# A change to a kernel

A Trainium2 kernel in Tile for eight cores. Each change is traced through the code before it is run; then its result is given, and at the end why.

## The inputs

From the reference program:

~~~python
D_MODEL = 1024
BATCH = 1
SEQ = 256
DEPTH = 2
CTX_LEN = 256
GRID_W = 64
D_FF = 2816
GLA_HEADS = 4
GLA_DK = 128
GLA_DV = 256
GLA_KEY = GLA_HEADS * GLA_DK
GLA_VAL = GLA_HEADS * GLA_DV
GLA_GATE_RANK = 16
GLA_GATE_TEMP = 16.0
GLA_CHUNK = 64
CONV_WIDTH = 1024
MLA_HEADS = 8
MLA_Q_RANK = 512
MLA_KV_RANK = 256
MLA_NOPE = 128
MLA_ROPE = 64
MLA_V = 128
ATTN_BLOCK = 128
ROPE_THETA = 10000.0
N_BRANCH = 3
N_MOD = 9
LN_EPS = 1e-6
DEEPNORM_ALPHA = (2.0 * DEPTH) ** 0.25
DEEPNORM_BETA = (8.0 * DEPTH) ** -0.25
IN_SIZES = (GLA_KEY, GLA_KEY, GLA_VAL, GLA_VAL, GLA_GATE_RANK, GLA_GATE_RANK,
            CONV_WIDTH, CONV_WIDTH, CONV_WIDTH,
            MLA_Q_RANK, MLA_KV_RANK, MLA_ROPE,
            N_BRANCH * D_MODEL)
IN_WIDTH = GLA_KEY * 2 + GLA_VAL * 2 + GLA_GATE_RANK * 2 + CONV_WIDTH * 3 + MLA_Q_RANK + MLA_KV_RANK + MLA_ROPE + N_BRANCH * D_MODEL
kernel_name = "hybrid_gla_shortconv_mla_dit_trunk"
_drawn_inputs = setup_float32
def setup_float32(seed: int = 0) -> dict:
    key = jax.random.key(0)
    ks = jax.random.split(key, 32)
    nrm = lambda k, shape, s: jax.random.normal(k, shape, jnp.float32) * s
    d = D_MODEL
    return {
        "x": nrm(ks[0], (BATCH, SEQ, d), 1.0),
        "c": nrm(ks[1], (BATCH, d), 1.0),
        "ctx": nrm(ks[2], (BATCH, CTX_LEN, d), 1.0),
        "c_ctx": nrm(ks[3], (d,), 1.0),
        "ada_w": nrm(ks[4], (DEPTH, d, N_MOD * d), d ** -0.5),
        "ada_b": nrm(ks[5], (DEPTH, N_MOD * d), 0.01),
        "ln_w": 1.0 + nrm(ks[6], (DEPTH, 3, d), 0.01),
        "ln_b": nrm(ks[7], (DEPTH, 3, d), 0.01),
        "ffn_w13": nrm(ks[8], (DEPTH, 2, d, 2 * D_FF), d ** -0.5),
        "ffn_w2": nrm(ks[9], (DEPTH, 2, D_FF, d), D_FF ** -0.5 * DEEPNORM_BETA),
        "w_in": nrm(ks[10], (DEPTH, d, IN_WIDTH), d ** -0.5),
        "b_gate": nrm(ks[11], (DEPTH, N_BRANCH * d), 0.01),
        "gla_decay_w": nrm(ks[12], (DEPTH, 2, GLA_GATE_RANK, GLA_KEY), GLA_GATE_RANK ** -0.5),
        "gla_decay_b": nrm(ks[13], (DEPTH, 2, GLA_KEY), 0.01),
        "gla_norm": 1.0 + nrm(ks[14], (DEPTH, GLA_VAL), 0.01),
        "gla_proj": nrm(ks[15], (DEPTH, GLA_VAL, d), GLA_VAL ** -0.5),
        "conv_w": nrm(ks[16], (DEPTH, 3, CONV_WIDTH), 3 ** -0.5),
        "conv_proj": nrm(ks[17], (DEPTH, CONV_WIDTH, d), CONV_WIDTH ** -0.5),
        "mla_q_norm": 1.0 + nrm(ks[18], (DEPTH, MLA_Q_RANK), 0.01),
        "mla_w_uq": nrm(ks[19], (DEPTH, MLA_Q_RANK, MLA_HEADS * (MLA_NOPE + MLA_ROPE)), MLA_Q_RANK ** -0.5),
        "mla_kv_norm": 1.0 + nrm(ks[20], (DEPTH, MLA_KV_RANK), 0.01),
        "mla_w_ukv": nrm(ks[21], (DEPTH, MLA_KV_RANK, MLA_HEADS * (MLA_NOPE + MLA_V)), MLA_KV_RANK ** -0.5),
        "mla_proj": nrm(ks[22], (DEPTH, MLA_HEADS * MLA_V, d), (MLA_HEADS * MLA_V) ** -0.5),
        "w_out": nrm(ks[23], (DEPTH, d, d), d ** -0.5 * DEEPNORM_BETA),
    }
def setup_float32(seed=0):
    import zlib
    import numpy as np
    out = dict(_drawn_inputs(seed))
    spreads = {}
    factors = {'ada_b': 4.446,
     'b_gate': 8.0,
     'gla_decay_b': 8.0,
     'gla_norm': 8.0,
     'mla_q_norm': 8.0,
     'mla_w_uq': 2.723,
     'mla_kv_norm': 8.0}
    for name, (base, spread) in spreads.items():
        noise = np.random.default_rng([zlib.crc32(name.encode()), seed]).standard_normal(out[name].shape)
        drawn = base * np.exp(spread * noise) if base else spread * noise
        out[name] = jnp.asarray(drawn.astype(out[name].dtype))
    for name, factor in factors.items():
        out[name] = (out[name] * factor).astype(out[name].dtype)
    return out
def setup_inputs():
    return {k: jnp.asarray(v).astype(jnp.bfloat16) for k, v in setup_float32(0).items()}
~~~

## The kernel

This version passes the check below. Parts that the changes do not touch are left out, as marked.

~~~python
import numpy as np
from concourse import mybir
import concourse.bass as bass
BF = mybir.dt.bfloat16
F32 = mybir.dt.float32
F16 = mybir.dt.float16
U16 = mybir.dt.uint16
I32 = mybir.dt.int32
AF = mybir.ActivationFunctionType
OP = mybir.AluOpType
P = 128
ALL = ("core_a", "core_b", "hbm")
ALPHA = 4.0 ** 0.25
EPS = 1e-6
TOK = 256
OWN = 32
DF = 352
# ... lines 18 to 31 stand in the diff
        "gla_norm": (None, ALL),
        "gla_proj": (None, None, ALL),
        "conv_w": (None, None, ALL),
        "conv_proj": (None, None, ALL),
        "mla_w_uq": (None, None, ALL),
        "mla_w_ukv": (None, None, ALL),
        "mla_proj": (None, None, ALL),
        "w_out": (None, ALL, None),
    }
def _tables():
    i = np.arange(128)
    same = (i[:, None] // 64) == (i[None, :] // 64)
    mf = (same & (i[:, None] <= i[None, :])).astype(np.float32)
    mb = (same & (i[:, None] >= i[None, :])).astype(np.float32)
    t = np.arange(256)
    rows, cols = t // 64, t % 64
    inv = (10000.0 ** (-np.arange(16, dtype=np.float32) / 16)).astype(np.float32)
    tab = np.zeros((128, 256), np.float32)
    for base, pos in ((0, rows), (32, cols)):
# ... lines 51 to 55 left out
    eye = np.eye(128, dtype=np.float32)
    perm = np.concatenate([np.arange(16, 32), np.arange(0, 16), np.arange(48, 64), np.arange(32, 48)])
    rp = np.zeros((128, 128), np.float32)
    rp[:64, :64] = np.eye(64)
    rp[perm, 64 + np.arange(64)] = 1.0
    jj = np.tile(np.eye(64, dtype=np.float32), (2, 2))
    return np.concatenate([eye, mf, mb, tab, rp, jj], axis=1)
def _selectors():
    s = np.zeros((8, 128, 8), np.float32)
    for r in range(8):
        for q in range(8):
            if q // 2 == r // 2:
                s[r, :, q] = 1.0 / 256
    return s
class Kernel:
    def __init__(self, tc, ins, out):
        self.tc, self.nc, self.ins, self.out = tc, tc.nc, ins, out
        self.flip = 0
    def ps(self, dt=F32):
        return self.pp.tile([P, 512 if dt == F32 else 1024], dt, name="ps", tag="ps", bufs=8)
    def wk(self, shape, dt, tag, bufs=2):
        for key, (names, n) in SHARED_TAGS.items():
            if tag in names:
                return self.wp.tile(shape, dt, name=tag, tag=key, bufs=n)
        return self.wp.tile(shape, dt, name=tag, tag=tag, bufs=bufs)
    def mm(self, out, lhsT, rhs, start, stop):
        return self.nc.tensor.matmul(out, lhsT=lhsT, rhs=rhs, start=start, stop=stop, skip_group_check=True)
    def evac(self, out, in_):
        self.flip ^= 1
        if self.flip:
            self.nc.scalar.copy(out, in_)
        else:
            self.nc.vector.tensor_copy(out, in_)
    def send(self, dst, src, pattern, form):
        sem = self.sems.pop(0)
        inc = self.cc.remote_dma_broadcast_einops(dst, src, remote_sem=sem, **{form: pattern})
        self.cc.wait_inc(sem, 16, acquire=[self.sync_ap.get(id(dst), dst)])
    def allgather(self, dst, src):
        self.send(dst, src, "R p f -> S p R f", "repeat")
    def run(self):
        tc, nc, ins = self.tc, self.nc, self.ins
        self.sync_ap = {}
        with tc.sbuf_pool(name="consts", bufs=1) as cp, tc.sbuf_pool(name="weights", bufs=1) as wtp, \
                tc.sbuf_pool(name="work", bufs=2) as wp, tc.psum_pool(name="psum", bufs=8) as pp, tc.tile_pool(name="dram", bufs=1, space=bass.MemoryType.DRAM) as dp:
            self.cp, self.wtp, self.wp, self.pp = cp, wtp, wp, pp
            self.hall = [cp.tile([P, 8, 256], F16, name=f"hall{g}") for g in range(2)]
            self.yr = [cp.tile([P, 8, 256], F16, name=f"yr{g}") for g in range(2)]
# ... lines 103 to 132 stand in the diff
                self.ln_stage(l, 0, g)
            self.load_ffn(l, 1)
# ... lines 135 to 137 left out
            if last:
                self.ln_stage(l, 1, 0)
# ... lines 140 to 194 stand in the diff
        self.glr = []
        for g in range(2):
            t = cp.tile([33, 256], F16, name=f"glr{g}")
            nc.gpsimd.memset(t[32:33, :], 1.0)
            self.glr.append(t)
# ... lines 200 to 203 left out
        for l in range(2):
            t = cp.tile([33, 256], BF, name=f"dw{l}")
            nc.gpsimd.memset(t[:], 0.0)
            for d in range(2):
# ... lines 208 to 235 stand in the diff
            nc.sync.dma_start(out=stg2[b + 6:b + 7, :], in_=ins["gla_norm"][l:l + 1, :])
            nc.sync.dma_start(out=stg2[b + 7:b + 11, :], in_=ins["mla_q_norm"][l].rearrange("(k p) -> k p", p=P))
            nc.sync.dma_start(out=stg2[b + 11:b + 13, :], in_=ins["mla_kv_norm"][l].rearrange("(k p) -> k p", p=P))
        ps = self.ps(BF)
        nc.tensor.transpose(ps[:, 0:26], stg2[:], self.eye[0:26, 0:26])
# ... lines 241 to 312 stand in the diff
        w13 = []
        for h in range(2):
# ... lines 315 to 325 stand in the diff
    def load_mixer(self, l):
        nc, ins, pid = self.nc, self.ins, self.pid
        src = ins["w_in"][l].rearrange("(k p) c -> p k c", p=P)
        hq = (pid // 2) * 128
        segs = {"lat": 6176, "q": hq, "k": hq + 512, "v": pid * 128 + 1024, "r": pid * 128 + 2048,
                "glr": 3072, "z7": pid * 128 + 4128, "z8": pid * 128 + 5152, "z6": pid * 128 + 3104,
                "g0": pid * 128 + 7008, "g1": pid * 128 + 8032, "g2": pid * 128 + 9056}
        w = {}
        def load(s):
# ... lines 335 to 348 stand in the diff
        for s in ("r", "z7", "z8", "z6", "g0", "g1", "g2"):
# ... lines 350 to 415 stand in the diff
        w13, w2 = self.wff[l, i]
        h = self.h[g]
        hid = self.wk([P, 3, 256], F16, "hid")
        for m, rows in enumerate(FF_ROWS):
            ps = self.ps()
            for j in range(2):
                for k in range(8):
# ... lines 423 to 432 stand in the diff
        yr = self.yr[g]
        def bc(v):
            return v.unsqueeze(2).to_broadcast([P, 8, OWN])
        ps = self.ps()
# ... lines 437 to 448 stand in the diff
        mean, ex2 = st[:, 0:32], st[:, 32:64]
# ... lines 450 to 467 stand in the diff
            for k in range(8):
                nc.tensor.transpose(pt[0:OWN, k * 128:(k + 1) * 128], zb[:, k, :], self.eye16[:])
            o = self.wk([OWN, 1024], BF, "outtok", 1)
            nc.vector.tensor_copy(o[:], pt[0:OWN, :])
            self.send(self.fin[:], o[:], "R p f -> S (R p) f", "repeat")
# ... lines 473 to 479 stand in the diff
            nc.vector.tensor_tensor(out=hf[:], in0=hm[:], in1=bc(B1[:, :, g]), op=OP.add)
            nc.scalar.copy(hl[:, 0], hf[:])
            nc.vector.tensor_tensor(out=hl[:, 1], in0=hf[:], in1=hl[:, 0], op=OP.subtract)
        else:
            nc.vector.tensor_tensor(out=hl[:, 0], in0=hm[:], in1=bc(B1[:, :, g]), op=OP.add)
        self.allgather(self.hall[g][:], hl[:, 0].rearrange("p k t -> p (k t)"))
        if s == 0:
            self.latents(l, g, hl)
        hall = self.hall[g]
        self.h[g] = lambda k: hall[:, :, k * OWN:(k + 1) * OWN]
# ... lines 490 to 496 stand in the diff
        nc, w = self.nc, self.wmix[l]
        ps = self.ps()
        for m in range(7):
            mc = 64 if m == 6 else 128
            for k in range(8):
                self.mm(ps[0:mc, m * 64:m * 64 + 64].rearrange("p (s t) -> p s t", s=2), w["lat"][:, k, m * 128:m * 128 + mc], hl[:, :, k, :], k == 0, k == 7)
        lt = self.wk([P, 7, OWN], F32, "l_lt")
        lo = self.wk([P, 7, OWN], F32, "l_t")
        pv = ps[:, 0:448].rearrange("p (m s t) -> p m s t", m=7, s=2)
        nc.scalar.copy(lo[:, 0:6], pv[:, 0:6, 1, :])
# ... lines 507 to 523 stand in the diff
            kc = self.wk([P, OWN], F32, "l_kc")
            nc.vector.tensor_tensor(out=kc[:], in0=rk[:, 0:OWN], in1=self.rown[:], op=OP.mult)
# ... lines 526 to 535 stand in the diff
        self.allgather(self.lat[g][:], ln[:].rearrange("p m s t -> p (m s t)"))
    def project(self, out, w, g):
        h = self.h[g]
        for k in range(8):
            self.mm(out, w[:, k, :], h(k), k == 0, k == 7)
# ... lines 541 to 553 left out
    def gla(self, l, g, full):
# ... lines 555 to 581 left out
        bc = self.ps()
# ... lines 583 to 656 left out
        sq = self.wk([P, 256], BF, "g_sq")
        nc.scalar.activation(sq[:], po[:, 0:256], AF.Square)
        on = self.wk([P, 256], F32, "g_on")
        nc.vector.tensor_scalar(on[:], po[:, 0:256], self.vec2[:, l, 6:7], None, op0=OP.mult)
        ss = self.ps()
        for a in range(2):
            self.mm(ss[:, a:a + 1], sq[:, a * 128:(a + 1) * 128], self.onecol[:], True, True)
        row = self.wk([P, 2], F32, "g_row")
        nc.vector.tensor_copy(row[:], ss[:, 0:2])
        self.allgather(self.stat[l][g][:], row[:])
# ... lines 667 to 676 stand in the diff
            d = self.wk([P, 128], F16, "diag", 4)
            self.nc.vector.tensor_scalar(d[:], self.eye16[:], cols[:, i:i + 1], None, op0=OP.mult)
            self.mm(out[:, i * 128:(i + 1) * 128], self.ones[1][:], d[:], True, True)
    def gla_finish(self, l, g, u):
        nc = self.nc
        pick = self.wk([P, 8, 2], F32, "g_pick")
# ... lines 683 to 691 stand in the diff
        nc.vector.tensor_tensor(out=ub[:], in0=u[:], in1=rs[:, 0:256], op=OP.mult)
        self.allgather(self.br[g][0][:], ub[:])
    def conv(self, l, g):
        nc, w = self.nc, self.wmix[l]
        ps = self.ps()
        self.project(ps[:, 0:256], w["z7"], g)
        self.project(ps[:, 256:512], w["z8"], g)
        z7 = self.wk([P, 256], F32, "c_z7")
# ... lines 700 to 707 left out
        nc.vector.scalar_tensor_tensor(out=t[:], in0=pad[:, 2:258], scalar=self.vec2[:, l, 2:3], in1=t[:], op0=OP.mult, op1=OP.add)
        cb = self.wk([P, 256], F16, "c_cb")
        nc.vector.tensor_tensor(out=cb[:], in0=p6[:, 0:256], in1=t[:], op=OP.mult)
        self.allgather(self.br[g][1][:], cb[:])
    def gates(self, l, g):
        nc, w = self.nc, self.wmix[l]
        sig = self.wk([P, 3, 256], F16, "gateS")
        for j in range(3):
# ... lines 716 to 723 stand in the diff
        self.nc.vector.tensor_tensor(out=lo, in0=src, in1=hi, op=OP.subtract)
    def mla(self, l, g, full):
        nc, w = self.nc, self.wmix[l]
        lat = self.lat[g][:].rearrange("p r (m s t) -> p m s r t", m=7, s=2)
        if g == 1:
            self.kn = self.wk([P, 2, 2, 256], F16, "m_kn", 1)
            self.vv = self.wk([P, 4, 128], F16, "m_vv", 1)
# ... lines 731 to 737 left out
        ps = self.ps()
# ... lines 739 to 768 left out
        for a in range(2):
# ... lines 770 to 779 left out
            nm = self.wk([P, 1], F32, "m_nm")
# ... lines 781 to 795 left out
    def merge(self, l, g, E):
        nc, w = self.nc, self.wmix[l]
        acc = None
        mb = self.wk([P, 256], F16, "mg_mb")
        for n, j in enumerate((1, 0, 2)):
            ps = self.ps()
            for k in range(8):
                self.mm(ps[:, 0:256], w["p%d" % j][:, k, :], self.br[g][j][:, k, :], k == 0, k == 7)
            t = self.wk([P, 256], F32, "mg_t%d" % n)
            nc.vector.tensor_tensor(out=t[:], in0=ps[:, 0:256], in1=E[:, j, :], op=OP.mult)
# ... lines 806 to 811 stand in the diff
~~~

## The check

Each version is built for the chip and then run in the instruction-level simulator with its race detector on. The run must end, and the outputs must be finite and agree with the reference within bounds. A version can fail by a data race, a semaphore race, a deadlock, NaN or inf, wrong values, a read of memory that it has not written, or a refusal by the build. The simulator fills memory that was never written with NaN and refuses most reads of bytes that still belong to an earlier tile. Tile gives a tile its slot at its first write; tiles of one tag take their slots in the order in which the code first writes them, while other ready work may be reordered; a deadlock over slots is found when the kernel is built. The race detector takes semaphore waits and drains, with what follows from them, as order. Queue order serves between TensorE's matmuls and transposes, except in the row-tile case below; on another engine it does not order a compute instruction's write after an earlier compute instruction's read, whatever the distance. It also counts as data races, when nothing orders them, two engines on one PSUM bank and 32-partition quadrant, reads included; two matmuls from different row tiles of one tiling mode into one bank and quadrant; and two Pool instructions in which different Q7 cores both read or both write the same 16 partitions, the cores being counted from each operand's start partition. Most reads of SBUF or PSUM bytes last written under another tensor's name are refused, padding included.

## Change 1, to the kernel above

~~~diff
--- before.py
+++ after.py
@@ -18,14 +18,13 @@
 CORES = [list(range(8))]
 FF_ROWS = (128, 128, 96)
 SHARED_TAGS = {
-    "f1": ("ffe ffu ln_t1 ln_xc ln_xh ln_hm ln_z ln_hf g_on g_e g_us c_z7 c_t mg_t0 mg_t1 mg_t2 gE m_qc l_lt l_t".split(), 8),
+    "f1": ("ffe ffu ln_t1 ln_xc ln_xw ln_hm ln_z ln_hf g_on g_e g_us c_z7 c_t mg_t0 mg_t1 mg_t2 gE m_qc l_lt l_t".split(), 8),
     "f2": ("g_ab g_gd g_en g_eb g_ke g_qe outtok ln_rq".split(), 6),
     "b1": ("g_vt g_v g_sq c_cb g_ub m_ob mg_mb ln_zb m_vt".split(), 6),
     "b2": ("g_qh g_kd g_kdt m_pr m_pts m_qn m_qr ln_hl".split(), 6),
 }
 def input_shard_spec():
     return {
-        "ada_w": (None, None, ALL),
         "ffn_w2": (None, None, ALL, None),
         "gla_decay_w": (None, None, None, ("core_a", "core_b")),
         "gla_decay_b": (None, None, ("core_a", "core_b")),
@@ -103,30 +102,30 @@
             self.lat = [cp.tile([P, 8, 448], F16, name=f"lat{g}") for g in range(2)]
             self.br = [[cp.tile([P, 8, 256], F16, name=f"br{j}_{g}") for j in range(3)] for g in range(2)]
             self.stat = [[cp.tile([P, 8, 2], F32, name=f"stat{g}") for g in range(2)]] * 2
-            self.mall = [cp.tile([P, 8, 18], F32, name=f"mall{l}") for l in range(2)]
+            self.mall = [cp.tile([P, 8, n], F32, name=f"mall{i}") for i, n in enumerate((4, 14, 18))]
             self.fin = dp.tile([8 * OWN, 1024], BF, name="fin")
             shared = self.hall + self.yr + self.lat + self.br[0] + self.br[1] + self.stat[0] + self.mall + [self.fin]
-            nc.scalar.preload_act_table_set("exp_and_others")
+            nc.scalar.preload_act_table_set("natural_log_exp_and_others")
             with tc.collective(replica_groups=CORES, shared_outs=[t[:] for t in shared], sems=52) as cc:
                 self.cc = cc
                 self.sems = list(cc.sems)
                 self.body()
     def body(self):
+        self.loads = []
+        self.paced = False
         self.setup()
-        self.load_ada(0)
+        self.modulate_first()
         self.load_ffn(0, 0)
-        self.first_tokens()
-        self.mods(0)
-        self.load_mixer(0)
-        self.load_ada(1)
-        self.mods(1)
-        self.stage_vectors()
-        self.modulate_first()
+        self.load_mods(1, 0)
+        self.setup_rest()
+        self.mods(1, 0)
+        self.stage_vector(0, 0)
+        self.stage_vector(0, 1)
+        self.paced = True
         for l in range(2):
             last = l == 1
-            if l == 1:
-                self.load_ffn(1, 0)
-                self.load_mixer(1)
+            if l == 0:
+                self.load_mixer(0)
             for g in (1, 0):
                 self.ffn(l, 0, g)
             for g in (1, 0):
@@ -140,55 +139,126 @@
                 self.ffn(l, 1, 0)
                 self.ln_stage(l, 2, 0, final=True)
             else:
+                self.load_mods(2, 1)
+                self.mods(2, 1)
+                self.stage_vector(0, 2)
+                self.stage_vector(1, 0)
+                self.stage_vector(1, 1)
+                self.stage_vector(1, 2)
                 for g in (1, 0):
                     self.ln_stage(l, 1, g)
+                self.load_ffn(1, 0)
+                self.load_mixer(1)
                 for g in (1, 0):
                     self.ffn(l, 1, g)
                 for g in (1, 0):
                     self.ln_stage(l, 2, g)
+    def load(self, out, in_):
+        d = self.nc.sync.dma_start(out=out, in_=in_)
+        if self.paced and len(self.loads) >= 3:
+            self.tc.add_manual_dep(d.ins, self.loads[-3].ins.name,
+                                   mybir.DependencyInfo(mybir.DependencyClass.Sync, mybir.DependencyReason.DATA), reason="pace loads")
+        self.loads.append(d)
     def setup(self):
         nc, cp, ins = self.nc, self.cp, self.ins
-        self.pid = nc.sync.partition_id()
-        pid = self.pid
         tab = nc.inline_tensor(_tables(), name="tables")
-        sel = nc.inline_tensor(_selectors(), name="selectors")
-        ct = self.wk([P, 896], F32, "ys", 2)
-        nc.sync.dma_start(out=ct[:], in_=tab[:, :])
-        self.sel = cp.tile([P, 8], F32, name="sel")
-        nc.sync.dma_start(out=self.sel[:], in_=sel[bass.ds(pid, 1), :, :].rearrange("a b c -> (a b) c"))
         cst = cp.tile([16, P], BF, name="cst")
         nc.sync.dma_start(out=cst[0:8, :], in_=ins["c"][0, :].rearrange("(k p) -> k p", p=P))
         nc.sync.dma_start(out=cst[8:16, :], in_=ins["c_ctx"][:].rearrange("(k p) -> k p", p=P))
+        ct = self.wk([P, 896], F32, "ys", 2)
+        nc.sync.dma_start(out=ct[:, 0:128], in_=tab[:, 0:128])
+        self.pid = nc.sync.partition_id()
+        pid = self.pid
+        self.load_mods(0, 0)
+        raw = {}
+        for g in (1, 0):
+            src = ins["x" if g == 0 else "ctx"][0]
+            raw[g] = self.br[g][0][:].bitcast(BF).rearrange("p a b -> p (a b)").rearrange("p (a b) -> p a b", a=2)
+            nc.sync.dma_start(out=raw[g], in_=src.rearrange("(a p) f -> p a f", p=P))
+        nc.sync.dma_start(out=ct[:, 128:896], in_=tab[:, 128:896])
+        self.ct, self.tab = ct, tab
         self.eye = cp.tile([P, P], BF, name="eye")
         nc.vector.tensor_copy(self.eye[:], ct[:, 0:128])
-        self.maskf = cp.tile([P, P], U16, name="maskf")
-        self.maskb = cp.tile([P, P], U16, name="maskb")
-        nc.vector.tensor_copy(self.maskf[:], ct[:, 128:256])
-        nc.vector.tensor_copy(self.maskb[:], ct[:, 256:384])
-        self.tri = cp.tile([P, 2, P], F32, name="tri")
-        nc.vector.tensor_scalar(self.tri[:].rearrange("p a b -> p (a b)"), ct[:, 128:384], 1.0 / 16, None, op0=OP.mult)
-        rtab = cp.tile([P, 256], F32, name="rtab")
-        nc.vector.tensor_copy(rtab[:], ct[:, 384:640])
-        self.rtab = rtab[:]
-        self.rp = cp.tile([P, P], F32, name="rp")
-        nc.vector.tensor_copy(self.rp[:], ct[:, 640:768])
-        self.jj = cp.tile([P, P], F32, name="jj")
-        nc.vector.tensor_copy(self.jj[:], ct[:, 768:896])
         self.eye16 = cp.tile([P, P], F16, name="eye16")
         nc.vector.tensor_copy(self.eye16[:], ct[:, 0:128])
-        self.rown = cp.tile([P, OWN], F32, name="rown")
-        nc.sync.dma_start(out=self.rown[:], in_=tab[:, bass.ds(pid * OWN + 384, OWN)])
         self.ones = {}
-        for n, dt in ((1024, F32), (512, F32), (256, F32), (1, F16)):
+        for n, val, dt in ((1024, 1.0 / 1024, BF), (512, 0.5, F16), (256, 1.0, F16), (1, 1.0, F16)):
             t = cp.tile([P, P], dt, name=f"ones{n}")
-            nc.vector.memset(t[:], 1.0 / n)
+            nc.gpsimd.memset(t[:], val)
             self.ones[n] = t
         self.onecol = cp.tile([P, 1], F16, name="onecol")
-        nc.vector.memset(self.onecol[:], 1.0)
+        nc.gpsimd.memset(self.onecol[:], 1.0)
         self.eps = cp.tile([P, 1], F32, name="eps")
         nc.vector.memset(self.eps[:], EPS)
         self.one = cp.tile([P, 1], F32, name="one")
         nc.vector.memset(self.one[:], 1.0)
+        ps = self.ps(BF)
+        nc.tensor.transpose(ps[:, 0:16], cst[:], self.eye[0:16, 0:16])
+        e = cp.tile([P, 16], F32, name="sct_e")
+        s32 = cp.tile([P, 16], F32, name="sct_s")
+        self.sigmoid(e[:], ps[:, 0:16], e[:])
+        nc.vector.tensor_tensor(out=s32[:], in0=ps[:, 0:16], in1=e[:], op=OP.mult)
+        self.sct = cp.tile([P, 2, 16], BF, name="sct")
+        nc.vector.tensor_copy(self.sct[:, 0, :], s32[:])
+        nc.vector.tensor_tensor(out=self.sct[:, 1, :], in0=s32[:], in1=self.sct[:, 0, :], op=OP.subtract)
+        self.vec, self.vecA = [], []
+        self.load_vec(0)
+        self.mod = [cp.tile([P, 72, 2], F32, name=f"mod{l}") for l in range(2)]
+        self.mods(0, 0)
+        for g in (1, 0):
+            xt = self.hall[g]
+            for hf in range(2):
+                ps = self.ps(BF)
+                for k in range(4):
+                    for a in range(2):
+                        nc.tensor.transpose(ps[:, k * 256 + a * 128:k * 256 + a * 128 + 128],
+                                            raw[g][:, a, (4 * hf + k) * 128:(4 * hf + k + 1) * 128], self.eye[:])
+                self.evac(xt[:, 4 * hf:4 * hf + 4, :].rearrange("p a b -> p (a b)"), ps[:])
+    def load_vec(self, l):
+        nc, cp, ins = self.nc, self.cp, self.ins
+        stg = cp.tile([120, P], BF, name=f"stg{l}")
+        nc.sync.dma_start(out=stg[0:72, :], in_=ins["ada_b"][l].rearrange("(k p) -> k p", p=P))
+        nc.sync.dma_start(out=stg[72:96, :], in_=ins["ln_w"][l].rearrange("s (k p) -> (s k) p", p=P))
+        nc.sync.dma_start(out=stg[96:120, :], in_=ins["ln_b"][l].rearrange("s (k p) -> (s k) p", p=P))
+        ps = self.ps(BF)
+        nc.tensor.transpose(ps[:, 0:120], stg[:], self.eye[0:120, 0:120])
+        v = cp.tile([P, 120], F32, name=f"vec{l}")
+        nc.vector.tensor_copy(v[:], ps[:, 0:120])
+        self.vec.append(v)
+        va = cp.tile([P, 48], F32, name=f"vecA{l}")
+        nc.gpsimd.tensor_scalar(va[:], v[:, 72:120], ALPHA, None, op0=OP.mult)
+        self.vecA.append(va)
+    def setup_rest(self):
+        nc, cp, ins, pid, ct, tab = self.nc, self.cp, self.ins, self.pid, self.ct, self.tab
+        sel = nc.inline_tensor(_selectors(), name="selectors")
+        self.xr = [None, None]
+        for g in (1, 0):
+            src = ins["x" if g == 0 else "ctx"][0]
+            o = self.br[g][1][:].bitcast(BF)[0:OWN, 0:4, :].rearrange("p a b -> p (a b)")
+            nc.sync.dma_start(out=o, in_=src[bass.ds(pid * OWN, OWN), :])
+            ps = self.ps(BF)
+            for k in range(8):
+                nc.tensor.transpose(ps[:, k * OWN:(k + 1) * OWN], o[:, k * 128:(k + 1) * 128], self.eye[0:OWN, 0:OWN])
+            xr = self.wk([P, 8, OWN], F32, f"xr{g}", 1)
+            nc.vector.tensor_scalar(xr[:].rearrange("p a b -> p (a b)"), ps[:, 0:256], ALPHA, None, op0=OP.mult)
+            self.xr[g] = xr
+        self.sel = cp.tile([P, 8], F32, name="sel")
+        nc.sync.dma_start(out=self.sel[:], in_=sel[bass.ds(pid, 1), :, :].rearrange("a b c -> (a b) c"))
+        self.maskf = cp.tile([P, P], U16, name="maskf")
+        self.maskb = cp.tile([P, P], U16, name="maskb")
+        nc.gpsimd.tensor_copy(self.maskf[:], ct[:, 128:256])
+        nc.gpsimd.tensor_copy(self.maskb[:], ct[:, 256:384])
+        self.tri = cp.tile([P, 2, P], F32, name="tri")
+        nc.gpsimd.tensor_scalar(self.tri[:].rearrange("p a b -> p (a b)"), ct[:, 128:384], 1.0 / 16, None, op0=OP.mult)
+        rtab = cp.tile([P, 256], F32, name="rtab")
+        nc.gpsimd.tensor_copy(rtab[:], ct[:, 384:640])
+        self.rtab = rtab[:]
+        self.rp = cp.tile([P, P], F32, name="rp")
+        nc.gpsimd.tensor_copy(self.rp[:], ct[:, 640:768])
+        self.jj = cp.tile([P, P], F32, name="jj")
+        nc.gpsimd.tensor_copy(self.jj[:], ct[:, 768:896])
+        self.rown = cp.tile([P, OWN], F32, name="rown")
+        nc.sync.dma_start(out=self.rown[:], in_=tab[:, bass.ds(pid * OWN + 384, OWN)])
         t = cp.tile([P, 2, 2, P], F16, name="at")
         nc.gpsimd.memset(t[:], 0.0)
         self.at = [t, t]
@@ -208,28 +278,9 @@
                 nc.sync.dma_start(out=t[16 * d:16 * d + 16, 128 * d:128 * d + 128], in_=ins["gla_decay_w"][l, d])
             nc.sync.dma_start(out=t[32:33, :], in_=ins["gla_decay_b"][l].rearrange("a b -> (a b)").unsqueeze(0))
             self.dw.append(t)
-        ps = self.ps(BF)
-        nc.tensor.transpose(ps[:, 0:16], cst[:], self.eye[0:16, 0:16])
-        e = cp.tile([P, 16], F32, name="sct_e")
-        s32 = cp.tile([P, 16], F32, name="sct_s")
-        nc.scalar.activation(e[:], ps[:, 0:16], AF.Tanh, scale=0.5)
-        nc.vector.tensor_scalar(s32[:], ps[:, 0:16], 0.5, None, op0=OP.mult)
-        self.sct = cp.tile([P, 2, 16], BF, name="sct")
-        self.silu2(s32[:], e[:], s32[:])
-        nc.vector.tensor_copy(self.sct[:, 0, :], s32[:])
-        nc.vector.tensor_tensor(out=self.sct[:, 1, :], in0=s32[:], in1=self.sct[:, 0, :], op=OP.subtract)
-        self.vec = []
+        self.load_vec(1)
         stg2 = cp.tile([26, P], BF, name="stg2")
         for l in range(2):
-            stg = cp.tile([120, P], BF, name=f"stg{l}")
-            nc.sync.dma_start(out=stg[0:72, :], in_=ins["ada_b"][l].rearrange("(k p) -> k p", p=P))
-            nc.sync.dma_start(out=stg[72:96, :], in_=ins["ln_w"][l].rearrange("s (k p) -> (s k) p", p=P))
-            nc.sync.dma_start(out=stg[96:120, :], in_=ins["ln_b"][l].rearrange("s (k p) -> (s k) p", p=P))
-            ps = self.ps(BF)
-            nc.tensor.transpose(ps[:, 0:120], stg[:], self.eye[0:120, 0:120])
-            v = cp.tile([P, 120], F32, name=f"vec{l}")
-            nc.vector.tensor_copy(v[:], ps[:, 0:120])
-            self.vec.append(v)
             b = 13 * l
             nc.sync.dma_start(out=stg2[b:b + 3, :], in_=ins["conv_w"][l])
             nc.sync.dma_start(out=stg2[b + 3:b + 6, :], in_=ins["b_gate"][l].rearrange("(j c) -> j c", j=3)[:, bass.ds(pid * 128, 128)])
@@ -241,72 +292,78 @@
         self.vec2 = cp.tile([P, 2, 13], F32, name="vec2")
         nc.vector.tensor_copy(self.vec2[:].rearrange("p a b -> p (a b)"), ps[:, 0:26])
         self.nbg = cp.tile([P, 2, 3], F32, name="nbg")
-        nc.vector.tensor_scalar(self.nbg[:], self.vec2[:, :, 3:6], 0.5, None, op0=OP.mult)
-    def silu2(self, out, th, num):
-        self.nc.vector.scalar_tensor_tensor(out=out, in0=th, scalar=1.0, in1=num, op0=OP.add, op1=OP.mult)
-    def rsqrt(self, y, v, tag):
+        nc.vector.tensor_scalar(self.nbg[:], self.vec2[:, :, 3:6], -1.0, None, op0=OP.mult)
+    def sigmoid(self, out, in_, tmp, bias=0.0):
         nc = self.nc
-        shape = list(v.shape)
-        a = self.wk(shape, F32, tag + "_a")
-        b = self.wk(shape, F32, tag + "_b")
-        nc.vector.tensor_scalar(a[:].bitcast(I32), v.bitcast(I32), 1, None, op0=OP.logical_shift_right)
-        nc.vector.tensor_scalar(y.bitcast(I32), a[:].bitcast(I32), -1.0, float(0x5F3759DF), op0=OP.mult, op1=OP.add)
-        for _ in range(3):
-            nc.vector.tensor_tensor(out=a[:], in0=y, in1=y, op=OP.mult)
-            nc.vector.scalar_tensor_tensor(out=b[:], in0=a[:], scalar=-0.5, in1=v, op0=OP.mult, op1=OP.mult)
-            nc.vector.scalar_tensor_tensor(out=y, in0=b[:], scalar=1.5, in1=y, op0=OP.add, op1=OP.mult)
-    def load_ada(self, l):
+        n = in_.shape[0]
+        nc.scalar.activation(tmp, in_, AF.Exp, scale=-1.0, bias=bias)
+        nc.scalar.activation(tmp, tmp, AF.Ln, bias=self.one[0:n])
+        nc.scalar.activation(out, tmp, AF.Exp, scale=-1.0)
+    def rsqrt(self, out, in_, tmp):
+        nc = self.nc
+        nc.scalar.activation(tmp, in_, AF.Ln, bias=self.eps[:])
+        nc.scalar.activation(out, tmp, AF.Exp, scale=-0.5)
+    MODS = ((0, 2, 0), (0, 7, 2048), (1, 9, 0))
+    def load_mods(self, i, l):
+        nc, (_, n, base) = self.nc, self.MODS[i]
+        src = self.ins["ada_w"][l].rearrange("(k p) c -> k p c", p=P)
         self.ada = []
-        src = self.ins["ada_w"][l].rearrange("(k p) c -> k p c", p=P)
+        if i == 0:
+            t = self.yr[0][:].bitcast(BF)
+            self.load(t, src[:, :, bass.ds(self.pid * 256, 256)].rearrange("k p c -> p k c"))
+            self.ada = [t[:, k, :] for k in range(8)]
+            return
         for k in range(8):
             t = self.wtp.tile([P, 1152], BF, name="ada", tag="ada", bufs=2)
-            self.nc.sync.dma_start(out=t[:], in_=src[k])
+            self.load(t[:, 0:n * 128], src[k][:, bass.ds(self.pid * (n * 128) + base, n * 128)])
             self.ada.append(t)
-    def mods(self, l):
-        nc = self.nc
-        ps = self.ps()
+    def mods(self, i, l):
+        nc, (_, n, base) = self.nc, self.MODS[i]
         sct = self.sct[:].rearrange("p s (j k) -> p k s j", j=2)
         acc = self.wk([P, 9, 2, 2], F32, "modacc")
-        accf = acc[:].rearrange("p a b c -> p (a b c)")
-        for k in range(8):
+        accf = acc[:].rearrange("p a b c -> p (a b c)")[:, 0:4 * n]
+        if i == 0:
             ps = self.ps()
-            for c in range(9):
-                self.mm(ps[:, 4 * c:4 * c + 4].rearrange("p (s j) -> p s j", s=2), self.ada[k][:, c * 128:(c + 1) * 128], sct[:, k, :, :], True, True)
-            if k == 0:
-                nc.vector.tensor_copy(accf, ps[:, 0:36])
-            else:
-                nc.vector.tensor_tensor(out=accf, in0=ps[:, 0:36], in1=accf, op=OP.add)
-        m = self.cp.tile([P, 18], F32, name=f"modsrc{l}")
-        nc.vector.tensor_tensor(out=m[:].rearrange("p (c j) -> p c j", j=2), in0=acc[:, :, 0, :], in1=acc[:, :, 1, :], op=OP.add)
-        self.allgather(self.mall[l][:], m[:])
-        md = self.cp.tile([P, 72, 2], F32, name=f"mod{l}")
-        nc.vector.tensor_tensor(out=md[:], in0=self.mall[l][:].rearrange("p r (c j) -> p (r c) j", j=2),
-                                in1=self.vec[l][:, 0:72].unsqueeze(2).to_broadcast([P, 72, 2]), op=OP.add)
-        if l == 0:
-            self.mod = []
-        self.mod.append(md)
+            for c in range(n):
+                for k in range(8):
+                    self.mm(ps[:, 4 * c:4 * c + 4].rearrange("p (s j) -> p s j", s=2), self.ada[k][:, c * 128:(c + 1) * 128], sct[:, k, :, :], k == 0, k == 7)
+            nc.vector.tensor_copy(accf, ps[:, 0:4 * n])
+        else:
+            for k in range(8):
+                ps = self.ps()
+                for c in range(n):
+                    self.mm(ps[:, 4 * c:4 * c + 4].rearrange("p (s j) -> p s j", s=2), self.ada[k][:, c * 128:(c + 1) * 128], sct[:, k, :, :], True, True)
+                if k == 0:
+                    nc.vector.tensor_copy(accf, ps[:, 0:4 * n])
+                else:
+                    nc.vector.tensor_tensor(out=accf, in0=ps[:, 0:4 * n], in1=accf, op=OP.add)
+        m = self.cp.tile([P, 2 * n], F32, name=f"modsrc{i}")
+        nc.vector.tensor_tensor(out=m[:].rearrange("p (c j) -> p c j", j=2), in0=acc[:, 0:n, 0, :], in1=acc[:, 0:n, 1, :], op=OP.add)
+        self.allgather(self.mall[i][:], m[:])
+        c0 = base // 128
+        nc.vector.tensor_tensor(out=self.mod[l][:, c0:c0 + 8 * n], in0=self.mall[i][:].rearrange("p r (c j) -> p (r c) j", j=2),
+                                in1=self.vec[l][:, c0:c0 + 8 * n].unsqueeze(2).to_broadcast([P, 8 * n, 2]), op=OP.add)
     def modv(self, l, m):
         return self.mod[l][:, 8 * m:8 * m + 8, :]
-    def stage_vectors(self):
+    def stage_vector(self, l, s):
         nc, cp = self.nc, self.cp
-        self.sv = {}
-        for l in range(2):
-            for s in range(3):
-                lw = self.vec[l][:, 72 + 8 * s:80 + 8 * s].unsqueeze(2).to_broadcast([P, 8, 2])
-                lb = self.vec[l][:, 96 + 8 * s:104 + 8 * s].unsqueeze(2).to_broadcast([P, 8, 2])
-                G = cp.tile([P, 8, 2], F32, name=f"G{l}{s}")
-                nc.vector.tensor_scalar(G[:], self.modv(l, 3 * s + 2), 1.0 if s == 1 else 0.5, None, op0=OP.mult)
-                W1 = B1 = None
-                if not (l == 1 and s == 2):
-                    nl, nm = (l, 3 * s + 3) if s < 2 else (l + 1, 0)
-                    W1 = cp.tile([P, 8, 2], F32, name=f"W1{l}{s}")
-                    B1 = cp.tile([P, 8, 2], F32, name=f"B1{l}{s}")
-                    t = self.wk([P, 8, 2], F32, "svt")
-                    nc.vector.tensor_scalar(t[:], self.modv(nl, nm + 1), 1.0, None, op0=OP.add)
-                    nc.vector.tensor_tensor(out=W1[:], in0=t[:], in1=lw, op=OP.mult)
-                    nc.vector.tensor_tensor(out=t[:], in0=t[:], in1=lb, op=OP.mult)
-                    nc.vector.tensor_tensor(out=B1[:], in0=t[:], in1=self.modv(nl, nm), op=OP.add)
-                self.sv[l, s] = (G, W1, B1)
+        if (l, s) == (0, 0):
+            self.sv = {}
+        lw = self.vec[l][:, 72 + 8 * s:80 + 8 * s].unsqueeze(2).to_broadcast([P, 8, 2])
+        lb = self.vec[l][:, 96 + 8 * s:104 + 8 * s].unsqueeze(2).to_broadcast([P, 8, 2])
+        G = cp.tile([P, 8, 2], F32, name=f"G{l}{s}")
+        nc.vector.tensor_scalar(G[:], self.modv(l, 3 * s + 2), 1.0 if s == 1 else 0.5, None, op0=OP.mult)
+        W1 = B1 = None
+        if not (l == 1 and s == 2):
+            nl, nm = (l, 3 * s + 3) if s < 2 else (l + 1, 0)
+            W1 = cp.tile([P, 8, 2], F32, name=f"W1{l}{s}")
+            B1 = cp.tile([P, 8, 2], F32, name=f"B1{l}{s}")
+            t = self.wk([P, 8, 2], F32, "svt")
+            nc.vector.tensor_scalar(t[:], self.modv(nl, nm + 1), 1.0, None, op0=OP.add)
+            nc.vector.tensor_tensor(out=W1[:], in0=t[:], in1=lw, op=OP.mult)
+            nc.vector.tensor_tensor(out=t[:], in0=t[:], in1=lb, op=OP.mult)
+            nc.vector.tensor_tensor(out=B1[:], in0=t[:], in1=self.modv(nl, nm), op=OP.add)
+        self.sv[l, s] = (G, W1, B1)
     def load_ffn(self, l, i):
         nc = self.nc
         src = self.ins["ffn_w13"][l, i].rearrange("(k p) c -> p k c", p=P)
@@ -315,11 +372,11 @@
             t = self.wtp.tile([P, 4, 2, DF], BF, name="w13", tag="w13", bufs=3)
             w13.append(t)
             for j in range(2):
-                nc.sync.dma_start(out=t[:, :, j, :], in_=src[:, 4 * h:4 * h + 4, bass.ds(self.pid * DF + 2816 * j, DF)])
+                self.load(t[:, :, j, :], src[:, 4 * h:4 * h + 4, bass.ds(self.pid * DF + 2816 * j, DF)])
         w2 = self.wtp.tile([P, 3, 1024], BF, name="w2", tag="w2", bufs=2)
         s2 = self.ins["ffn_w2"][l, i]
-        nc.sync.dma_start(out=w2[:, 0:2, :], in_=s2[0:256, :].rearrange("(k p) c -> p k c", p=P))
-        nc.sync.dma_start(out=w2[0:96, 2, :], in_=s2[256:352, :])
+        self.load(w2[:, 0:2, :], s2[0:256, :].rearrange("(k p) c -> p k c", p=P))
+        self.load(w2[0:96, 2, :], s2[256:352, :])
         if i == 0 and l == 0:
             self.wff = {}
         self.wff[l, i] = (w13, w2)
@@ -335,14 +392,14 @@
             n = {"glr": 32, "lat": 832}.get(s, 128)
             t = self.wtp.tile([P, 8, n], BF, name="wi_" + s, tag="wi_" + s, bufs=1)
             o = segs[s]
-            nc.sync.dma_start(out=t[:], in_=src[:, :, o:o + n] if isinstance(o, int) else src[:, :, bass.ds(o, n)])
+            self.load(t[:], src[:, :, o:o + n] if isinstance(o, int) else src[:, :, bass.ds(o, n)])
             w[s] = t
         for s in ("lat", "glr", "q", "k", "v"):
             load(s)
         wq = self.wtp.tile([P, 4, 256], BF, name="wq", tag="wq", bufs=1)
-        nc.sync.dma_start(out=wq[:, :, 0:192], in_=ins["mla_w_uq"][l].rearrange("(k p) c -> p k c", p=P))
+        self.load(wq[:, :, 0:192], ins["mla_w_uq"][l].rearrange("(k p) c -> p k c", p=P))
         wkv = self.wtp.tile([P, 2, 256], BF, name="wkv", tag="wkv", bufs=1)
-        nc.sync.dma_start(out=wkv[:], in_=ins["mla_w_ukv"][l].rearrange("(k p) c -> p k c", p=P))
+        self.load(wkv[:], ins["mla_w_ukv"][l].rearrange("(k p) c -> p k c", p=P))
         for b, o in ((0, 16), (16, 0), (32, 48), (48, 32)):
             nc.gpsimd.tensor_copy(wq[:, :, 192 + b:208 + b], wq[:, :, 128 + o:144 + o])
         w["uq"], w["ukv"] = wq, wkv
@@ -350,66 +407,43 @@
             load(s)
         for n, key in enumerate(("gla_proj", "conv_proj", "mla_proj")):
             t = self.wtp.tile([P, 8, 128], BF, name="proj%d" % n, tag="proj%d" % n, bufs=1)
-            nc.sync.dma_start(out=t[:], in_=ins[key][l].rearrange("(k p) c -> p k c", p=P))
+            self.load(t[:], ins[key][l].rearrange("(k p) c -> p k c", p=P))
             w["p%d" % n] = t
         t = self.wtp.tile([P, 1024], BF, name="wout", tag="wout", bufs=1)
-        nc.sync.dma_start(out=t[:], in_=ins["w_out"][l])
+        self.load(t[:], ins["w_out"][l])
         w["out"] = t
         if l == 0:
             self.wmix = {}
         self.wmix[l] = w
-    def first_tokens(self):
-        nc = self.nc
-        self.xr = [None, None]
-        self.xtps = {}
-        raw = {}
-        for g in (1, 0):
-            src = self.ins["x" if g == 0 else "ctx"][0]
-            t = self.br[g][0][:].bitcast(BF).rearrange("p a b -> p (a b)").rearrange("p (a b) -> p a b", a=2)
-            nc.sync.dma_start(out=t, in_=src.rearrange("(a p) f -> p a f", p=P))
-            raw[g] = t
-        for g in (1, 0):
-            src = self.ins["x" if g == 0 else "ctx"][0]
-            o = self.br[g][1][:].bitcast(BF)[0:OWN, 0:4, :].rearrange("p a b -> p (a b)")
-            nc.sync.dma_start(out=o, in_=src[bass.ds(self.pid * OWN, OWN), :])
-            xt = self.hall[g]
-            for hf in range(2):
-                ps = self.ps(BF)
-                for k in range(4):
-                    for a in range(2):
-                        nc.tensor.transpose(ps[:, k * 256 + a * 128:k * 256 + a * 128 + 128],
-                                            raw[g][:, a, (4 * hf + k) * 128:(4 * hf + k + 1) * 128], self.eye[:])
-                self.evac(xt[:, 4 * hf:4 * hf + 4, :].rearrange("p a b -> p (a b)"), ps[:])
-            self.xtps[g] = xt
-            ps = self.ps(BF)
-            for k in range(8):
-                nc.tensor.transpose(ps[:, k * OWN:(k + 1) * OWN], o[:, k * 128:(k + 1) * 128], self.eye[0:OWN, 0:OWN])
-            xr = self.wk([P, 8, OWN], F32, f"xr{g}", 1)
-            nc.vector.tensor_copy(xr[:].rearrange("p a b -> p (a b)"), ps[:, 0:256])
-            self.xr[g] = xr
     def modulate_first(self):
         nc = self.nc
         sc1 = self.cp.tile([P, 8, 2], F32, name="sc1")
         nc.vector.tensor_scalar(sc1[:], self.modv(0, 1), 1.0, None, op0=OP.add)
         self.h = [None, None]
         for g in (1, 0):
-            xt = self.xtps[g]
+            xt = self.hall[g]
             for k in range(8):
                 if k % 2:
                     nc.scalar.activation(xt[:, k, :], xt[:, k, :], AF.Identity, scale=sc1[:, k, g:g + 1], bias=self.mod[0][:, k, g:g + 1])
                 else:
                     nc.vector.tensor_scalar(xt[:, k, :], xt[:, k, :], sc1[:, k, g:g + 1], self.mod[0][:, k, g:g + 1], op0=OP.mult, op1=OP.add)
             self.h[g] = (lambda xt: lambda k: xt[:, k, :])(xt)
-    def partial_out(self, g, lhs, rhs):
+    def partial_out(self, l, s, g, lhs, rhs):
         nc = self.nc
+        G = self.sv[l, s][0]
         ys = self.wk([P, 8, 8, OWN], F16, "ys", 2)
-        for c2 in range(4):
-            ps = self.ps()
-            for c in range(2):
-                n = len(rhs)
-                for q in range(n):
-                    self.mm(ps[:, c * 256:c * 256 + 256], lhs(q, 2 * c2 + c), rhs[q], q == 0, q == n - 1)
-            self.evac(ys[:, :, 2 * c2:2 * c2 + 2, :].rearrange("p s c t -> p c s t"), ps[:].rearrange("p (c s t) -> p c s t", c=2, s=8))
+        n = len(rhs)
+        for c in range(8):
+            if c % 2 == 0:
+                ps = self.ps()
+            o = ps[:, (c % 2) * 256:(c % 2) * 256 + 256]
+            for q in range(n):
+                self.mm(o, lhs(q, c), rhs[q], q == 0, q == n - 1)
+            dst, src = ys[:, :, c, :], o.rearrange("p (s t) -> p s t", s=8)
+            if c % 2:
+                nc.scalar.activation(dst, src, AF.Copy, scale=G[:, c, g:g + 1])
+            else:
+                nc.vector.tensor_scalar(dst, src, G[:, c, g:g + 1], None, op0=OP.mult)
         self.send(self.yr[g][:], ys[:].rearrange("p s c t -> p s (c t)"), "R p S f -> S p R f", "rearrange")
     def ffn(self, l, i, g):
         nc = self.nc
@@ -423,10 +457,10 @@
                     self.mm(ps[0:rows, j * 256:j * 256 + 256], w13[k // 4][:, k % 4, j, m * 128:m * 128 + rows], h(k), k == 0, k == 7)
             e = self.wk([P, 256], F32, "ffe")
             u = self.wk([P, 256], F32, "ffu")
-            nc.scalar.activation(e[0:rows], ps[0:rows, 0:256], AF.Tanh, scale=0.5)
-            self.silu2(u[0:rows], e[0:rows], ps[0:rows, 0:256])
-            nc.vector.scalar_tensor_tensor(out=hid[0:rows, m, :], in0=u[0:rows], scalar=0.5, in1=ps[0:rows, 256:512], op0=OP.mult, op1=OP.mult)
-        self.partial_out(g, lambda q, c: w2[0:FF_ROWS[q], q, c * 128:(c + 1) * 128], [hid[0:FF_ROWS[q], q, :] for q in range(3)])
+            self.sigmoid(e[0:rows], ps[0:rows, 0:256], e[0:rows])
+            nc.vector.tensor_tensor(out=u[0:rows], in0=ps[0:rows, 0:256], in1=e[0:rows], op=OP.mult)
+            nc.vector.tensor_tensor(out=hid[0:rows, m, :], in0=ps[0:rows, 256:512], in1=u[0:rows], op=OP.mult)
+        self.partial_out(l, 2 * i, g, lambda q, c: w2[0:FF_ROWS[q], q, c * 128:(c + 1) * 128], [hid[0:FF_ROWS[q], q, :] for q in range(3)])
     def ln_stage(self, l, s, g, final=False):
         nc = self.nc
         G, W1, B1 = self.sv[l, s]
@@ -437,12 +471,11 @@
         for R in range(8):
             self.mm(ps[:, 0:256], self.eye16[:], yr[:, R, :], R == 0, R == 7)
         y = ps[:, 0:256].rearrange("p (k t) -> p k t", k=8)
-        t1 = self.wk([P, 8, OWN], F32, "ln_t1")
-        nc.vector.tensor_tensor(out=t1[:], in0=y, in1=bc(G[:, :, g]), op=OP.mult)
-        rq = self.wk([P, 2, 8, OWN], F32, "ln_rq")
-        r = rq[:, 0]
-        nc.vector.scalar_tensor_tensor(out=r, in0=self.xr[g][:], scalar=ALPHA, in1=t1[:], op0=OP.mult, op1=OP.add)
-        nc.scalar.activation(rq[:, 1], r, AF.Square)
+        r = self.wk([P, 8, OWN], F32, "ln_t1")
+        nc.vector.tensor_tensor(out=r[:], in0=y, in1=self.xr[g][:], op=OP.add)
+        rq = self.wk([P, 2, 8, OWN], BF, "ln_rq")
+        nc.scalar.copy(rq[:, 0], r[:])
+        nc.vector.tensor_tensor(out=rq[:, 1], in0=r[:], in1=r[:], op=OP.mult)
         st = self.ps()
         for k in range(8):
             self.mm(st[:, 0:64].rearrange("p (a t) -> p a t", a=2), self.ones[1024][:], rq[:, :, k, :], k == 0, k == 7)
@@ -450,18 +483,20 @@
         m2 = self.wk([P, OWN], F32, "ln_m2")
         nc.scalar.activation(m2[:], mean, AF.Square)
         var = self.wk([P, OWN], F32, "ln_var")
-        nc.vector.scalar_tensor_tensor(out=var[:], in0=ex2, scalar=EPS, in1=m2[:], op0=OP.add, op1=OP.subtract)
+        nc.vector.tensor_tensor(out=var[:], in0=ex2, in1=m2[:], op=OP.subtract)
+        nc.vector.tensor_scalar(var[:], var[:], 0.0, None, op0=OP.max)
         rstd = self.wk([P, OWN], F32, "ln_rstd")
-        self.rsqrt(rstd[:], var[:], "ln_nw")
+        self.rsqrt(rstd[:], var[:], rstd[:])
+        rb = rstd[:].unsqueeze(1).to_broadcast([P, 8, OWN])
         xc = self.wk([P, 8, OWN], F32, "ln_xc")
-        nc.vector.tensor_tensor(out=xc[:], in0=r, in1=mean.unsqueeze(1).to_broadcast([P, 8, OWN]), op=OP.subtract)
-        xh = self.wk([P, 8, OWN], F32, "ln_xh")
-        nc.vector.tensor_tensor(out=xh[:], in0=xc[:], in1=rstd[:].unsqueeze(1).to_broadcast([P, 8, OWN]), op=OP.mult)
-        lw = bc(self.vec[l][:, 72 + 8 * s:80 + 8 * s])
-        lb = bc(self.vec[l][:, 96 + 8 * s:104 + 8 * s])
+        nc.vector.tensor_tensor(out=xc[:], in0=r[:], in1=mean.unsqueeze(1).to_broadcast([P, 8, OWN]), op=OP.subtract)
+        lw = bc((self.vec if final else self.vecA)[l][:, (72 if final else 0) + 8 * s:(80 if final else 8) + 8 * s])
+        lb = bc((self.vec if final else self.vecA)[l][:, (96 if final else 24) + 8 * s:(104 if final else 32) + 8 * s])
+        xw = self.wk([P, 8, OWN], F32, "ln_xw")
+        nc.vector.tensor_tensor(out=xw[:], in0=xc[:], in1=lw if final else bc(W1[:, :, g]), op=OP.mult)
         if final:
             z = self.wk([P, 8, OWN], F32, "ln_z")
-            nc.vector.tensor_tensor(out=z[:], in0=xh[:], in1=lw, op=OP.mult)
+            nc.vector.tensor_tensor(out=z[:], in0=xw[:], in1=rb, op=OP.mult)
             zb = self.wk([P, 8, OWN], F16, "ln_zb")
             nc.vector.tensor_tensor(out=zb[:], in0=z[:], in1=lb, op=OP.add)
             pt = self.ps(F16)
@@ -473,7 +508,7 @@
             nc.sync.dma_start(out=self.out[0], in_=self.fin[:])
             return
         hm = self.wk([P, 8, OWN], F32, "ln_hm")
-        nc.vector.tensor_tensor(out=hm[:], in0=xh[:], in1=bc(W1[:, :, g]), op=OP.mult)
+        nc.vector.tensor_tensor(out=hm[:], in0=xw[:], in1=rb, op=OP.mult)
         hl = self.wk([P, 2, 8, OWN], F16, "ln_hl")
         if s == 0:
             hf = self.wk([P, 8, OWN], F32, "ln_hf")
@@ -490,7 +525,8 @@
         if l == 1 and g == 1:
             return
         xr = self.wk([P, 8, OWN], F32, f"xr{g}", 1)
-        nc.gpsimd.tensor_tensor(out=xr[:], in0=xh[:], in1=lw, op=OP.mult)
+        nc.gpsimd.tensor_tensor(out=xr[:], in0=xc[:], in1=rb, op=OP.mult)
+        nc.gpsimd.tensor_tensor(out=xr[:], in0=xr[:], in1=lw, op=OP.mult)
         nc.gpsimd.tensor_tensor(out=xr[:], in0=xr[:], in1=lb, op=OP.add)
         self.xr[g] = xr
     def latents(self, l, g, hl):
@@ -507,17 +543,17 @@
         nc.scalar.copy(lo[0:64, 6], pv[0:64, 6, 1, :])
         nc.vector.tensor_tensor(out=lt[:, 0:6], in0=pv[:, 0:6, 0, :], in1=lo[:, 0:6], op=OP.add)
         nc.vector.tensor_tensor(out=lt[0:64, 6], in0=pv[0:64, 6, 0, :], in1=lo[0:64, 6], op=OP.add)
-        sq = self.wk([P, 6, OWN], F32, "l_t")
-        nc.scalar.activation(sq[:], lt[:, 0:6], AF.Square)
+        sq = self.wk([P, 6, OWN], F16, "l_sq")
+        nc.scalar.activation(sq[:], lt[:, 0:6], AF.Square, scale=1.0 / 16)
         st = self.ps()
         for k in range(6):
             if k < 4:
                 self.mm(st[:, 0:32], self.ones[512][:], sq[:, k, :], k == 0, k == 3)
             else:
                 self.mm(st[:, 32:64], self.ones[256][:], sq[:, k, :], k == 4, k == 5)
-        v = self.wk([P, 64], F32, "l_v")
         rs = self.wk([P, 64], F32, "l_rs")
-        nc.vector.tensor_scalar(v[:], st[:, 0:64], EPS, None, op0=OP.add)
+        self.rsqrt(rs[:], st[:, 0:64], rs[:])
+        nc.vector.tensor_tensor(out=lt[:, 0:6], in0=lt[:, 0:6], in1=self.vec2[:, l, 7:13].unsqueeze(2).to_broadcast([P, 6, OWN]), op=OP.mult)
         rk = self.ps()
         self.mm(rk[:, 0:OWN], (self.jj if g == 1 else self.rp)[0:64, :], lt[0:64, 6], True, True)
         if g == 0:
@@ -526,10 +562,8 @@
             rk = self.ps()
             self.mm(rk[:, 0:OWN], self.jj[:], kc[:], True, True)
         nc.vector.tensor_copy(lt[:, 6], rk[:, 0:OWN])
-        self.rsqrt(rs[:], v[:], "l_nw")
         for i, (a, b) in enumerate(((0, 4), (4, 6))):
             nc.vector.tensor_tensor(out=lt[:, a:b], in0=lt[:, a:b], in1=rs[:, 32 * i:32 * i + 32].unsqueeze(1).to_broadcast([P, b - a, OWN]), op=OP.mult)
-        nc.vector.tensor_tensor(out=lt[:, 0:6], in0=lt[:, 0:6], in1=self.vec2[:, l, 7:13].unsqueeze(2).to_broadcast([P, 6, OWN]), op=OP.mult)
         ln = self.wk([P, 7, 2, OWN], F16, "l_ln")
         nc.scalar.copy(ln[:, :, 0, :], lt[:])
         nc.vector.tensor_tensor(out=ln[:, :, 1, :], in0=lt[:], in1=ln[:, :, 0, :], op=OP.subtract)
@@ -667,10 +701,10 @@
         rp = self.ps()
         self.project(rp[:, 0:256], w["r"], g)
         e = self.wk([P, 256], F32, "g_e")
-        nc.scalar.activation(e[:], rp[:, 0:256], AF.Tanh, scale=0.5)
+        self.sigmoid(e[:], rp[:, 0:256], e[:])
         u = self.wk([P, 256], F32, "g_us")
-        self.silu2(u[:], e[:], rp[:, 0:256])
-        nc.vector.scalar_tensor_tensor(out=u[:], in0=u[:], scalar=0.5, in1=on[:], op0=OP.mult, op1=OP.mult)
+        nc.vector.tensor_tensor(out=u[:], in0=rp[:, 0:256], in1=e[:], op=OP.mult)
+        nc.vector.tensor_tensor(out=u[:], in0=u[:], in1=on[:], op=OP.mult)
         return u
     def spread(self, out, cols):
         for i in range(cols.shape[1]):
@@ -683,9 +717,8 @@
         nc.vector.tensor_tensor(out=pick[:], in0=self.stat[l][g][:], in1=self.sel[:].unsqueeze(2).to_broadcast([P, 8, 2]), op=OP.mult)
         ms = self.wk([P, 2], F32, "g_ms")
         nc.vector.reduce_sum(ms[:], pick[:].rearrange("p r a -> p a r"), axis=mybir.AxisListType.X)
-        nc.vector.tensor_scalar(ms[:], ms[:], EPS, None, op0=OP.add)
         rsc = self.wk([P, 2], F32, "g_rsc")
-        self.rsqrt(rsc[:], ms[:], "g_nw")
+        self.rsqrt(rsc[:], ms[:], rsc[:])
         rs = self.ps()
         self.spread(rs[:, 0:256], rsc[:])
         ub = self.wk([P, 256], F16, "g_ub")
@@ -716,8 +749,7 @@
             ps = self.ps()
             self.project(ps[:, 0:256], w["g%d" % j], g)
             e = self.wk([P, 256], F32, "gE")
-            nc.scalar.activation(e[:], ps[:, 0:256], AF.Tanh, scale=0.5, bias=self.nbg[:, l, j:j + 1])
-            nc.vector.tensor_scalar(sig[:, j, :], e[:], 0.5, 0.5, op0=OP.mult, op1=OP.add)
+            self.sigmoid(sig[:, j, :], ps[:, 0:256], e[:], bias=self.nbg[:, l, j:j + 1])
         return sig
     def split(self, hi, lo, src):
         self.nc.scalar.copy(hi, src)
@@ -806,6 +838,6 @@
             if acc is not None:
                 nc.vector.tensor_tensor(out=mb[:] if n == 2 else t[:], in0=t[:], in1=acc, op=OP.add)
             acc = t[:]
-        self.partial_out(g, lambda q, c: w["out"][:, c * 128:(c + 1) * 128], [mb[:]])
+        self.partial_out(l, 1, g, lambda q, c: w["out"][:, c * 128:(c + 1) * 128], [mb[:]])
 def kernel(tc, ins, outs):
     Kernel(tc, ins, outs[0]).run()
~~~

### Trace

1. The diff in order.
- SHARED_TAGS: `ln_xh` becomes `ln_xw` in "f1". The ada_w shard entry goes.
- run: `mall` becomes three tiles of 4, 14 and 18 columns, and the activation set changes.
- body: a new order, with modulation work in three pieces.
- `load`: pacing through a manual dependency.
- setup and setup_rest: staging in `yr[0]`, constants moved to gpsimd, new `vecA`.
- sigmoid and rsqrt use Exp and Ln.
- load_mods, mods and stage_vector are rewritten.
- partial_out scales by G, and ffn follows.
- ln_stage uses bf16 statistics and a prescaled `xr`.
- latents gets an F16 `l_sq`; gla, gla_finish, gates and merge follow.

2. Columns of ada_w. With the shard entry gone the array is full, 9216 wide.
- Piece 0 reads `pid * 256`, width 256: core 0 takes 0..255, core 7 takes 1792..2047.
- Piece 1 reads `pid * 896 + 2048`: core 0 starts at 2048, core 7 ends at 2048+7168 = 9216.
- Piece 2 reads `pid * 1152` for layer 1, ending at 9216.
- Gathered as `p r (c j) -> p (r c) j`, piece 0 gives mod columns 0..15 and piece 1 gives 16..71 (`c0 = 16`, `8 * n = 56`). mall widths 2n = 4, 14, 18 match `modsrc`.

Nothing is missing or doubled.

3. Is each mod column written before its read?
- modulate_first reads `modv(0, 1)` and columns 0..7, all from piece 0.
- stage_vector(0,0) reads chunks 2, 3, 4 and (0,1) reads 5, 6, 7, after `mods(1, 0)`.
- (0,2) reads chunk 8 of layer 0 and chunks 0, 1 of layer 1; it stands after `mods(2, 1)`.
- That call needs `vec[1]`, filled by `load_vec(1)` in setup_rest.
- ffn(0,1) needs `sv[0,2]`, staged before it.

Each read has its writer.

4. Could a peer's write into `yr[0]` meet this core's first ada columns? The load is `t = self.yr[0][:].bitcast(BF)`, and matmuls read it in mods(0,0). A peer sends into yr[0] in ffn(0,0,0), whose h is modulated by `mod[0]`, which waits for mall[0] from all eight cores. This core's share leaves only after the last matmul: ps, `accf`, `m`, allgather. The semaphore chain orders read before remote write. The name stays yr0, so no foreign-name read arises.

5. The other staging. Raw tokens lie in `br[g][0]`, own tokens in `br[g][1]`. A peer's conv(0,g) send into br[g][1] needs hall[g], which needs this core's ln_stage(0,0,g), which reads `xr[g]`, made from those own tokens. br[g][0] is read even earlier, for the hall that ffn uses. Both are ordered by data.

6. PSUM in mods(0,0) and partial_out. In mods, group c=0 runs k=0..7 to its end before c=1 starts. The Trainium skill (PSUM page) says first_mm clears bits over the bank, not data, so finished groups keep their values. In partial_out, c=0 fills columns 0..255 and VectorE reads them; c=1 starts in the same bank and ScalarE reads 256..511. Is the PE write beside the VectorE read a collision? They are one tile, and Tile serializes two engines on one bank of a tensor. The c=7 pair behaves alike, and no accumulation is open across the second start.

7. G's algebra. Partial sums at channel c*128+p are multiplied by `G[:, c, g]`, as `bc(G[:, :, g])` did after the sum. ffn passes 2*i (0 or 2), merge passes 1, matching ln_stage's s. Then r = y + xr with xr already times ALPHA: setup_rest multiplies by ALPHA, and later `xr` is xc*rb*lw+lb with vecA. vecA columns 8s.. and 24+8s.. are scaled vec 72.. and 96... The normalized h uses W1 and B1 from unscaled `vec`. At the final stage unscaled lw and lb are chosen. The values agree.

8. Statistics. `ones[1024]` is bf16 1/1024, exact, against bf16 `rq`. Rounding averages over 1024 channels; var is clamped at 0 and rsqrt adds eps, so Ln sees at least 1e-6. In latents (x/16)^2 × 0.5 summed is sum/512, and × 1.0 is sum/256. Both dtypes are F16. gla_finish drops its eps add but rsqrt supplies it. No NaN route appears.

9. Sigmoid: exp(-x), Ln with bias 1, exp(-·). For gates the bias is -b, giving sigmoid(x+b). `self.one[0:n]` covers 96 or 128 partitions, and the tile is set before first use. Overflow would need x near -88, far beyond these inputs. The products keep one PSUM operand each (`ps`, then `e` or `u` in SBUF).

10. Legality on gpsimd: ct copies, `va` from SBUF `v`, memsets and `xr` products all stay in SBUF. In-place `xr` starts at partition 0 in all operands, so each Q7 core keeps its own 16 partitions.

11. Slots and pacing.
- load_mods(1,0) writes 8 ada tiles into 2 slots; tile 2 waits for mods(1,0) matmuls, whose ps tiles come after setup_rest's. Do setup_rest's DMAs need ada? They use br and const tiles, so they may go ahead.
- Loads of w13: ffn(0,0) takes tiles 0, 1; ffn(0,1) takes 2, 3; load_ffn(1,0) takes 4, 5, with tile 5 on tile 2's slot. It waits for ffn(0,1), which depends on earlier loads only.
- load_mixer(1) is paced behind those; its single slots wait on mixer(0) readers already written above.
- Every pace edge points to an earlier load.

No cycle closes.

12. Tags and space. In "f1", one non-final ln_stage with latents holds r, xc, xw, hm, hf, l_lt, l_t: seven of eight. The late gpsimd reads of xc depend on nothing later. `ct` occupies one of two `ys` slots until setup_rest's copies. New bytes: vecA 384, l_sq 768; freed: ones 768, l_v 512, rsqrt scratch over 1024. Growth is not positive.

13. Semaphores: one more send than before. Printed calls give about 39 of 52; sends in left-out lines are unseen, and the margin looks ample.

14. Weighing: no step produced a fault. The riskiest new access is ada staged in `yr[0]`, closed by `self.allgather(self.mall[i][:], m[:])`, which no peer can pass before the matmuls read it. Residual risk is bf16 statistics and unseen lines using changed helpers. The forecast is that the version passes.

Verdict before the run: it passes the check (chance of passing: 80 in 100).

### Result

The version deadlocked.

~~~text
concourse.bass_interp.DeadlockException: Deadlock detected!
Tile ada_277 (needed by I-278, InstDMACopy from kernel.py::157) is waiting for a slot of tag 'ada' (without tag= or offset=, a tile's tag is its name) of pool 'weights' (bufs=2); all of that tag's slots are held by ada_273, ada_275.
If the tiles on a line above must be live at the same time, raise bufs= for their tag or give some of them another tag.
Core 0, ins I-280, InstDMACopy from kernel.py::157 deadlocked waiting for instruction I-278, InstDMACopy from kernel.py::157 to start in instruction I-280
Core 0, ins I-282, InstDMACopy from kernel.py::157 deadlocked waiting for instruction I-280, InstDMACopy from kernel.py::157 to start in instruction I-282
Core 0, ins I-289, InstDMACopy from kernel.py::238 deadlocked waiting for instruction I-288, InstDMACopy from kernel.py::157 to start in instruction I-289
Core 0, ins I-291, InstMatmult from kernel.py::241 deadlocked waiting for instruction I-289, InstDMACopy from kernel.py::238 to complete in instruction I-291
Core 0, ins I-292, InstMatmult from kernel.py::241 deadlocked waiting for instruction I-289, InstDMACopy from kernel.py::238 to complete in instruction I-292
Core 0, ins I-292, InstMatmult from kernel.py::241 deadlocked waiting for instruction I-291, InstMatmult from kernel.py::241 to start in instruction I-292
Core 0, ins I-293, InstMatmult from kernel.py::241 deadlocked waiting for instruction I-289, InstDMACopy from kernels/tile
~~~

## Trying a fix

Tile ada_277, needed by load I-278, finds both `ada` slots held by ada_273 and ada_275. Change 1 set this off by placing `self.load_mods(1, 0)` before `self.setup_rest()`. Only the matmuls of `mods(1, 0)` free those slots. The loads I-278, I-280 and I-282 start in order, and I-289, likely the own-token load with `bass.ds(pid * OWN, OWN)`, waits for I-288 to start. Matmuls I-291 and I-292 of `setup_rest` wait for I-289 and precede the ada matmuls on TensorE, so the circle closes. The rest is cut. A repair must put every `setup_rest` load before the ada loads; swapping two calls does it, whereas eight slots would cost space. `load_mods(2, 1)` already stands directly before `mods(2, 1)`.

~~~diff
--- before.py
+++ after.py
@@ -117,6 +117,6 @@
         self.modulate_first()
         self.load_ffn(0, 0)
+        self.setup_rest()
         self.load_mods(1, 0)
-        self.setup_rest()
         self.mods(1, 0)
         self.stage_vector(0, 0)
~~~

With the swap, the eight ada loads follow all staging loads, and the matmuls that free each slot need only earlier tiles, so this circle is gone. No tile or semaphore is added. The deadlock may have hidden a later fault: the manual pacing edges, the reuse of `yr[0]` or the bf16 statistics. The third `w13` tile wait, in `load_ffn(1, 0)`, needs only `ffn(0, 1)`, whose weights were loaded earlier, so a pass is likelier than not. Chance of passing: 77 in 100.

The patched version passed the check.

The run confirms that the swap removes the deadlock and that no second fault shows in the check; the patched version was not run on a chip. The patch cures the fault. It gives up issuing the second ada piece before the `setup_rest` loads. "A repair must put every `setup_rest` load before the ada loads" is too strong: moving `self.mods(1, 0)` up to stand directly after `self.load_mods(1, 0)` looks open too, but was not tried.

## Why change 1 failed

Tiles of one tag are first written in code order, by the check's rule. The matmuls of `mods(1, 0)` write later tiles of tag "ps" than the transposes of `setup_rest`, so they cannot run ahead of them.

Before the change, `first_tokens()` also stood between `load_ada(0)` and `mods(0)`, but the ada loads read the static `src[k]`. Likely it is because these loads are register-addressed that I-289 keeps its start order behind I-288, as the message shows.

On a chip. The build stops while the instructions are being ordered, so no program exists and nothing reaches a chip.

The trace in hindsight. Step 11 went wrong. It counted "8 ada tiles into 2 slots" and noted that the matmuls' ps tiles "come after setup_rest's", then let setup_rest's DMAs "go ahead" because their buffers are br and const tiles. It did not ask whether a load written after six blocked loads on `nc.sync` could start first, nor compare `src[k]` with the new `src[k][:, bass.ds(self.pid * (n * 128) + base, n * 128)]`.

Only the start order among the loads remained to settle. "No cycle closes" was unsupported, and the run shows it false; step 14's "no step produced a fault" and its forecast rest on it.

The pacing edges discussed there play no part: `self.paced` is still False at these loads. The recounts in steps 2 and 12 hold: 9216 columns, vecA 384 and l_sq 768 bytes. Step 13's one more send holds too, from three `mods` calls instead of two; its total of about 39 cannot be recounted in full, since some of the mixer's calls stand in left-out lines.

To carry over. When a change loads more tiles of a tag than it has slots and puts other loads, and work that must go ahead of the readers and needs those loads, before the readers, trace whether those loads can start past the blocked ones. Check especially when loads turn from static to register-held offsets.
